# Feed-forward block: new split of the second matmul between the seven-product slab path and the plain path, with the phase table, slab pacing and last turn times retuned

A Trainium2 kernel in Tile, reviewed for correctness before it was run.

## The reference

~~~python
import math
import jax, jax.numpy as jnp
from jax import lax
import numpy as np
D_MODEL = 2048
BATCH = 1
SEQ = 256
DEPTH = 2
N_A_LAYERS = DEPTH // 2
N_B_LAYERS = DEPTH - N_A_LAYERS
MEM_LEN = 256
MEM_HEADS = 4
MEM_HEAD_DIM = 128
MEM_WIDTH = MEM_HEADS * MEM_HEAD_DIM
MIX_WIDTH = D_MODEL
POOL_WIDTH = MIX_WIDTH - MEM_WIDTH
POOL_WINDOWS = (2, 4, 8, 16)
N_POOL_GROUPS = len(POOL_WINDOWS)
POOL_GROUP = POOL_WIDTH // N_POOL_GROUPS
DIFF_HEAD_DIM = 64
DIFF_V_DIM = 2 * DIFF_HEAD_DIM
DIFF_HEADS = POOL_WIDTH // DIFF_V_DIM
DIFF_QK_WIDTH = DIFF_HEADS * DIFF_HEAD_DIM
DIFF_V_WIDTH = DIFF_HEADS * DIFF_V_DIM
KV_WIDTH = 2 * DIFF_QK_WIDTH + DIFF_V_WIDTH
ROPE_THETA = 500000.0
ROPE_DIM = DIFF_HEAD_DIM // 4
D_FF = 4 * D_MODEL
Q_BLOCK = 128
EPS = 1e-6
NEG_INF = -1e30
kernel_name = 'yoco_pool_diffattn_memory_hybrid'
def rms_norm(x, g):
    xf = x.astype(jnp.float32)
    y = xf * lax.rsqrt(jnp.mean(xf * xf, axis=-1, keepdims=True) + EPS)
    return (y * g.astype(jnp.float32)).astype(x.dtype)
def rope_tables(seq):
    pos = jnp.arange(seq, dtype=jnp.float32)
    inv = ROPE_THETA ** (-(jnp.arange(ROPE_DIM // 2, dtype=jnp.float32) * 2.0) / ROPE_DIM)
    ang = pos[:, None] * inv[None, :]
    return jnp.cos(ang), jnp.sin(ang)
def partial_rope(t, cos, sin):
    half = ROPE_DIM // 2
    c = cos[None, :, None, :].astype(t.dtype)
    s = sin[None, :, None, :].astype(t.dtype)
    r1, r2, rest = t[..., :half], t[..., half:ROPE_DIM], t[..., ROPE_DIM:]
    return jnp.concatenate([r1 * c - r2 * s, r1 * s + r2 * c, rest], axis=-1)
def causal_multiscale_pool(u):
    B, S, _ = u.shape
    groups = u.astype(jnp.float32).reshape(B, S, N_POOL_GROUPS, POOL_GROUP)
    csum = jnp.cumsum(groups, axis=1)
    t = jnp.arange(S)
    outs = []
    for g, w in enumerate(POOL_WINDOWS):
        cg = csum[:, :, g]
        lag = jnp.pad(cg, ((0, 0), (w, 0), (0, 0)))[:, :S]
        count = jnp.minimum(t + 1, w).astype(jnp.float32)[None, :, None]
        outs.append((cg - lag) / count)
    mean = jnp.stack(outs, axis=2)
    return (mean - groups).astype(u.dtype)
def memory_cross_attention(q, mem, mem_norm_g, w_mem_kv, mq_g, mk_g):
    B, S, _ = q.shape
    M = mem.shape[1]
    mkv = rms_norm(mem, mem_norm_g) @ w_mem_kv
    k = mkv[..., :MEM_WIDTH].reshape(B, M, MEM_HEADS, MEM_HEAD_DIM)
    v = mkv[..., MEM_WIDTH:].reshape(B, M, MEM_HEADS, MEM_HEAD_DIM)
    q = rms_norm(q.reshape(B, S, MEM_HEADS, MEM_HEAD_DIM), mq_g)
    k = rms_norm(k, mk_g)
    s = jnp.einsum('bqhd,bkhd->bhqk', q, k).astype(jnp.float32) * (MEM_HEAD_DIM ** -0.5)
    p = jax.nn.softmax(s, axis=-1).astype(v.dtype)
    o = jnp.einsum('bhqk,bkhd->bqhd', p, v)
    return o.reshape(B, S, MEM_WIDTH)
def differential_attention(q1, q2, k1, k2, v, lam):
    B, S, H, dk = q1.shape
    dv = v.shape[-1]
    nb = S // Q_BLOCK
    scale = dk ** -0.5
    key_pos = jnp.arange(S)
    def blockify(t):
        return t.reshape(B, nb, Q_BLOCK, H, dk).transpose(1, 0, 2, 3, 4)
    def one_block(args):
        q1b, q2b, start = args
        q_pos = start + jnp.arange(Q_BLOCK)
        mask = key_pos[None, :] <= q_pos[:, None]
        def probs(qb, k):
            s = jnp.einsum('bqhd,bkhd->bhqk', qb, k).astype(jnp.float32) * scale
            return jax.nn.softmax(jnp.where(mask, s, NEG_INF), axis=-1)
        a = probs(q1b, k1) - lam * probs(q2b, k2)
        return jnp.einsum('bhqk,bkhd->bqhd', a.astype(v.dtype), v)
    starts = jnp.arange(nb) * Q_BLOCK
    out = lax.map(one_block, (blockify(q1), blockify(q2), starts))
    return out.transpose(1, 0, 2, 3, 4).reshape(B, S, H, dv)
def shared_kv(x, kv_norm, w_kv, k_norm, cos, sin):
    B, S, _ = x.shape
    kv = rms_norm(x, kv_norm) @ w_kv
    k1 = kv[..., :DIFF_QK_WIDTH].reshape(B, S, DIFF_HEADS, DIFF_HEAD_DIM)
    k2 = kv[..., DIFF_QK_WIDTH:2 * DIFF_QK_WIDTH].reshape(B, S, DIFF_HEADS, DIFF_HEAD_DIM)
    v = kv[..., 2 * DIFF_QK_WIDTH:].reshape(B, S, DIFF_HEADS, DIFF_V_DIM)
    k1 = partial_rope(rms_norm(k1, k_norm), cos, sin)
    k2 = partial_rope(rms_norm(k2, k_norm), cos, sin)
    return k1, k2, v
def squared_relu_mlp(h, w1, w2):
    z = jax.nn.relu(h @ w1)
    return (z * z) @ w2
def setup_inputs(seed: int = 0) -> dict:
    key = jax.random.key(seed)
    ks = jax.random.split(key, 20)
    f32 = jnp.float32
    def nrm(k, shape, scale):
        return jax.random.normal(k, shape, f32) * scale
    def gain(k, shape, noise=0.02):
        return 1.0 + noise * jax.random.normal(k, shape, f32)
    return {
        'x': nrm(ks[0], (BATCH, SEQ, D_MODEL), 1.0),
        'mem': nrm(ks[1], (BATCH, MEM_LEN, D_MODEL), 1.0),
        'mix_norm': gain(ks[2], (DEPTH, D_MODEL)),
        'w_in': nrm(ks[3], (DEPTH, D_MODEL, MIX_WIDTH), D_MODEL ** -0.5),
        'w_out': nrm(ks[4], (DEPTH, MIX_WIDTH, D_MODEL), 0.5 * MIX_WIDTH ** -0.5),
        'mem_norm': gain(ks[5], (DEPTH, D_MODEL)),
        'w_mem_kv': nrm(ks[6], (DEPTH, D_MODEL, 2 * MEM_WIDTH), D_MODEL ** -0.5),
        'mem_q_norm': gain(ks[7], (DEPTH, MEM_HEAD_DIM)),
        'mem_k_norm': gain(ks[8], (DEPTH, MEM_HEAD_DIM)),
        'ffn_norm': gain(ks[9], (DEPTH, D_MODEL)),
        'w_ff1': nrm(ks[10], (DEPTH, D_MODEL, D_FF), D_MODEL ** -0.5),
        'w_ff2': nrm(ks[11], (DEPTH, D_FF, D_MODEL), 0.5 * D_FF ** -0.5),
        'pool_w': nrm(ks[12], (N_A_LAYERS, N_POOL_GROUPS, POOL_GROUP, POOL_GROUP), POOL_GROUP ** -0.5),
        'pool_scale': gain(ks[13], (N_A_LAYERS, POOL_WIDTH), 0.1),
        'kv_norm': gain(ks[14], (D_MODEL,)),
        'w_kv': nrm(ks[15], (D_MODEL, KV_WIDTH), D_MODEL ** -0.5),
        'k_norm': gain(ks[16], (DIFF_HEAD_DIM,)),
        'q_norm': gain(ks[17], (N_B_LAYERS, DIFF_HEAD_DIM)),
        'diff_lambda': nrm(ks[18], (N_B_LAYERS, 4, DIFF_HEAD_DIM), 0.1),
        'subln_norm': gain(ks[19], (N_B_LAYERS, DIFF_V_DIM)),
    }
def reference(x, mem, mix_norm, w_in, w_out, mem_norm, w_mem_kv, mem_q_norm, mem_k_norm,
              ffn_norm, w_ff1, w_ff2, pool_w, pool_scale, kv_norm, w_kv, k_norm, q_norm,
              diff_lambda, subln_norm):
    B, S, _ = x.shape
    cos, sin = rope_tables(S)
    sk1 = sk2 = sv = None
    for i in range(DEPTH):
        if i == N_A_LAYERS:
            sk1, sk2, sv = shared_kv(x, kv_norm, w_kv, k_norm, cos, sin)
        u = rms_norm(x, mix_norm[i]) @ w_in[i]
        if i < N_A_LAYERS:
            a = i
            pooled = causal_multiscale_pool(u[..., :POOL_WIDTH])
            token_out = jnp.einsum('bsgc,gcd->bsgd', pooled, pool_w[a]).reshape(B, S, POOL_WIDTH) * pool_scale[a]
            mem_q = u[..., POOL_WIDTH:]
        else:
            b = i - N_A_LAYERS
            lam_init = 0.8 - 0.6 * math.exp(-0.3 * i)
            q1 = u[..., :DIFF_QK_WIDTH].reshape(B, S, DIFF_HEADS, DIFF_HEAD_DIM)
            q2 = u[..., DIFF_QK_WIDTH:2 * DIFF_QK_WIDTH].reshape(B, S, DIFF_HEADS, DIFF_HEAD_DIM)
            q1 = partial_rope(rms_norm(q1, q_norm[b]), cos, sin)
            q2 = partial_rope(rms_norm(q2, q_norm[b]), cos, sin)
            lq = diff_lambda[b].astype(jnp.float32)
            lam = jnp.exp(jnp.sum(lq[0] * lq[1])) - jnp.exp(jnp.sum(lq[2] * lq[3])) + lam_init
            o = differential_attention(q1, q2, sk1, sk2, sv, lam)
            token_out = (rms_norm(o, subln_norm[b]) * (1.0 - lam_init)).reshape(B, S, DIFF_V_WIDTH)
            mem_q = u[..., 2 * DIFF_QK_WIDTH:]
        mem_out = memory_cross_attention(mem_q, mem, mem_norm[i], w_mem_kv[i], mem_q_norm[i], mem_k_norm[i])
        x = x + jnp.concatenate([token_out, mem_out], axis=-1) @ w_out[i]
        x = x + squared_relu_mlp(rms_norm(x, ffn_norm[i]), w_ff1[i], w_ff2[i])
    return x
_drawn_inputs = setup_inputs
def setup_inputs(seed=0):
    import zlib
    import numpy as np
    out = dict(_drawn_inputs(seed))
    spreads = {}
    factors = {'mix_norm': 6.318,
     'mem_norm': 8.0,
     'mem_q_norm': 8.0,
     'mem_k_norm': 8.0,
     'ffn_norm': 3.539,
     'kv_norm': 8.0,
     'k_norm': 8.0,
     'q_norm': 8.0,
     'subln_norm': 8.0}
    for name, (base, spread) in spreads.items():
        noise = np.random.default_rng([zlib.crc32(name.encode()), seed]).standard_normal(out[name].shape)
        drawn = base * np.exp(spread * noise) if base else spread * noise
        out[name] = __import__('jax').numpy.asarray(drawn.astype(out[name].dtype))
    for name, factor in factors.items():
        out[name] = (out[name] * factor).astype(out[name].dtype)
    return out
~~~

## The kernel before

This version passed the check below.

Parts that the change does not touch are left out, as marked.

~~~python
import math
from contextlib import ExitStack
import numpy as np
import concourse.bass as bass
import concourse.tile as tile
from concourse import mybir
from concourse._compat import with_exitstack
F32 = mybir.dt.float32
F32R = mybir.dt.float32r
BF16 = mybir.dt.bfloat16
AF = mybir.ActivationFunctionType
ALU = mybir.AluOpType
AX = mybir.AxisListType
PSUM = bass.MemoryType.PSUM
P = 128
T = 256
NK = 16
HEADS = 12
EPS = 1e-6
LAM_INIT = 0.8 - 0.6 * math.exp(-0.3)
NH = 725
NBLK = 5800
SLOTS, AHEAD, LOADS, KOFF, RAWS = 6, 3, 3, 2, 4
LAG = 4
CN = 0.5 ** (1.0 / 3.0)
LNC = math.log(CN)
G_MIX, G_MEM, G_FFN, G_KV = 0, 32, 64, 96
G_PS, G_MQ, G_MK, G_QN, G_KN, G_SUB = 112, 124, 126, 128, 129, 130
G_QR, G_KR = 131, 163
NPAR = 195
C_ID, C_MASK, C_COS, C_SIN, C_INV = 0, 128, 256, 288, 320
NCST = 336
NLAM = 256
WIN = (2, 4, 8, 16)
# ... lines 35 to 41 left out
class Plan:
# ... lines 43 to 48 left out
    def close(self):
        prep = []
        for job in self.jobs:
            if job[0] == "N" and job[1] // 2 in self.whole:
                if job[1] % 2:
                    continue
                job = ("R", job[1] // 2)
            if job[0] == "S" and job[2] == 0:
                prep.insert(max(0, len(prep) - KOFF), ("K", job[1]))
            prep.append(job)
# ... lines 59 to 62 left out
        for p in prep:
            if p[0] == "K":
                self.loads += [("S", p[1], 0), ("S", p[1], 1)]
            elif p[0] == "N" and p[1] % 2 == 0:
                self.loads.append(("N", p[1] // 2))
            elif p[0] == "R":
                self.loads.append(("N", p[1]))
            self.need[p] = len(self.loads) - 1
        rows = sorted(self.loads, key=lambda r: r[0] == "N" and 8 * r[1] + 8 > self.npos)
        self.row = {r: h for h, r in enumerate(rows)}
        of = {}
# ... lines 74 to 80 left out
class Feed:
    def __init__(self, tc, wst, wpool, rows, plan, dry):
# ... lines 83 to 90 left out
        self.extra = None
        self.more, self.lent, self.turn = [], {}, 0
        if not dry:
            self.hi = wpool.tile([P, SLOTS * 512], F32R, name="hi_ring")
            self.lo = wpool.tile([P, SLOTS * 512], F32R, name="lo_ring")
            self.busy = [False] * (SLOTS + 2)
            self.at = 0
    def load(self, upto):
        while self.lp < min(upto, len(self.plan.loads)):
# ... lines 100 to 102 left out
            if r[0] == "N":
                n = min(1024, (self.plan.npos - 8 * r[1]) * P)
                t = self.wpool.tile([P, 1024], F32, tag="raw", bufs=RAWS, name=f"raw{h}")
            else:
                self.turn += 1
                c = self.turn % (3 + len(self.more))
                if c > 2:
                    pool, tag = self.more[c - 3]
                    self.lent[r] = tag
                    t = pool.tile([P, 1024], F32, tag=tag, name=f"slab{h}")
                else:
                    t = self.rows.tile([P, 1024], F32, tag="rows", bufs=3, name=f"slab{h}")
                other = self.plan.row[("S", r[1], 1)]
            step = 512 if self.lp == 0 else 1024
            for c in range(0, n, step):
                m = min(step, n - c)
                self.nc.sync.dma_start(t[:, c : c + m], self.wst[h, :, c : c + m])
            if r[0] == "S" and r[2] == 0:
                self.nc.gpsimd.dma_start(
                    t[:, 512:1024], self.wst[other, :, 512:1024], accum_op=ALU.add
# ... lines 123 to 138 left out
    def _split(self, job, src, n):
# ... lines 140 to 143 left out
            hi, lo = self.hi[:, a * 512 : (a + n) * 512], self.lo[:, a * 512 : (a + n) * 512]
        else:
            c = (a - SLOTS) * 512
            hi, lo = (self.extra[:, b + c : b + c + n * 512] for b in (0, 1024))
        cast = self.nc.scalar.copy(hi, src)
        if self.pp < 2 or job[0] == "S" and job[2] == 0:
            self.tc.keep_in_program_order(cast)
        self.nc.vector.tensor_sub(lo, src, hi.bitcast(F32))
        self.split[job] = (hi, lo, range(a, a + n))
        return True
    def _prepare(self, p):
        sub, add = self.nc.vector.tensor_sub, self.nc.vector.tensor_add
        self.load(self.plan.need[p] + 1 + LOADS)
        if p[0] == "R":
            if not self._split(p, self.raw[("N", p[1])], 2):
                return False
            del self.raw[("N", p[1])]
            return True
        if p[0] == "N":
            r = ("N", p[1] // 2)
            c = p[1] % 2 * 512
            if not self._split(p, self.raw[r][:, c : c + 512], 1):
                return False
            if c:
                del self.raw[r]
            return True
        ra, rb = self.raw[("S", p[1], 0)], self.raw[("S", p[1], 1)]
        t = ra[:, 0:512]
        if p[0] == "K":
            return True
        src, n = ((ra, 2), (t, 1), (rb, 2), (rb, 2))[p[2]]
        if not self._split(p, src, n):
            return False
        if p[2] == 0:
            sub(t, t, ra[:, 512:1024])
        if p[2] == 2:
            two = rb.rearrange("p (a c) -> p a c", a=2)
            add(two, t.unsqueeze(1).to_broadcast([P, 2, 512]), two)
        if p[2] == 3:
            for r in (("S", p[1], 0), ("S", p[1], 1)):
                del self.raw[r]
                self.lent.pop(r, None)
        return True
    def fill(self, job):
        i = self.plan.where[job]
        while self.pp < min(i + 1 + AHEAD, len(self.plan.prep)):
            if not self._prepare(self.plan.prep[self.pp]):
                assert self.pp > i
                break
            self.pp += 1
    def free(self, job):
        for i in self.split.pop(job)[2]:
            self.busy[i] = False
    def skip(self, what):
        if self.dry:
            self.plan.entries.append(what)
        self.pos += what[4]
    def quad(self, what):
        job = ("N", self.pos // 4)
        if self.dry:
            self.plan.entries.append(what)
            if self.pos % 4 == 0:
                self.plan.jobs.append(job)
                if self.rows_whole:
                    self.plan.whole.add(self.pos // 8)
            return Nothing(), Nothing()
        if self.pos // 8 in self.plan.whole:
            job = ("R", self.pos // 8)
            if self.pos % 8 == 0:
                self.fill(job)
            c = self.pos // 4 % 2 * 512
            return tuple(x[:, c : c + 512] for x in self.split[job][:2])
        if self.pos % 4 == 0:
            self.fill(job)
        return self.split[job][:2]
    def block(self, what):
        hi, lo = self.quad(what)
        s = slice(self.pos % 4 * P, self.pos % 4 * P + P)
        return hi[:, s], lo[:, s]
    def used(self, n=1):
        self.pos += n
        if self.dry:
            self.plan.npos = self.pos
        elif (self.pos - 1) // 8 in self.plan.whole:
            if self.pos % 8 == 0:
                self.free(("R", self.pos // 8 - 1))
        elif self.pos % 4 == 0:
            self.free(("N", self.pos // 4 - 1))
    def slab(self, rows):
        if self.dry:
            self.plan.slabs.append(rows)
        self.slab_no += 1
        return self.slab_no - 1
    def job(self, n, j):
        job = ("S", n, j)
        if self.dry:
            self.plan.jobs.append(job)
            return Nothing(), Nothing()
        self.fill(job)
        return self.split[job][:2]
    def job_used(self, n, j):
        if not self.dry:
            self.free(("S", n, j))
STEPS = (1, 2, 3, 4, 6, 7, 8, 10)
NB = 26
PHASES = (
    ("A", 0, 2), ("B", 0, 6), ("A", 2, 11), ("B", 6, 16), ("A", 11, 21), ("B", 16, 26), ("A", 21, 32)
)
LAST = len(PHASES) - 1
def ffn_plan(tiles):
    ready = {}
    for t, what in enumerate(tiles):
        if what[0] == "f" and what[1] % 2:
            ready[what[1] // 2] = t + LAG
    jobs = [(p, i, j) for p, (_, a, b) in enumerate(PHASES) for i in range(a, b) for j in range(4)]
    items = []
    turns = {}
    phase = since = 0
    for t, what in enumerate(tiles):
        room = 2 if phase == 0 or since < 2 else 4
        if room == 4 and since % 2 and what[0] == "f":
            room = 5
        since += 1
        first = len(items)
        while jobs and room and ready[jobs[0][1]] <= t and jobs[0][0] == phase:
            items.append(("s", *jobs.pop(0)))
            room -= 1
            if not jobs or jobs[0][0] != phase:
                items.append(("end", phase))
                if PHASES[phase][2] == NB:
                    turns = {60 + h: h for h in range(4)}
                phase += 1
                since = 0
                break
        if t in turns:
            assert len(items) - first > 2
            items.insert(first + 2, ("turn", turns[t]))
        items.append(what)
    assert not jobs
    return items
class Halves:
    def __init__(self, parts, n=NK // 2):
        self.parts = parts
        self.n = n
    def __getitem__(self, key):
        p, k, *rest = key
        n = self.n
        if isinstance(k, slice):
            h = k.start // n
            k = slice(k.start - n * h, k.stop - n * h)
        else:
            h, k = divmod(k, n)
        return self.parts[h][(p, k, *rest)]
@with_exitstack
def trunk(ctx: ExitStack, tc: tile.TileContext, *args):
    plan = Plan()
    none = Nothing()
    program(none, none, plan, True, *[none] * len(args))
    plan.close()
    program(ctx, tc, plan, False, *args)
    return plan.order
def program(ctx, tc, plan, dry, xT, memT, par, lam, cst, wst, yT):
    nc = tc.nc
    cp = ctx.enter_context(tc.tile_pool(name="cp", bufs=1))
    sp = ctx.enter_context(tc.tile_pool(name="sp", bufs=1))
    wp = ctx.enter_context(tc.tile_pool(name="wp", bufs=1))
    tp = ctx.enter_context(tc.tile_pool(name="tp", bufs=1))
    vp = ctx.enter_context(tc.tile_pool(name="vp", bufs=1))
    pp = ctx.enter_context(tc.tile_pool(name="pp", bufs=1, space=PSUM))
    dp = ctx.enter_context(tc.tile_pool(name="dp", bufs=1, space=bass.MemoryType.DRAM))
    nc.scalar.preload_act_table_set("natural_log_exp_and_others")
    feed = Feed(tc, wst, wp, tp, plan, dry)
    acc = {}
    pend = {}
    now = [0]
    def at(d, fn, rank=0):
        pend.setdefault(now[0] + d, []).append((rank, fn))
    def tick():
        now[0] += 1
        for _, fn in sorted(pend.pop(now[0], []), key=lambda r: r[0]):
            fn()
    def flush():
        while pend:
            tick()
    def vt(name):
        return vp.tile([P, T], F32, tag="v", bufs=6, name=name)
    def bk(tag, name, shape=(P, 512)):
        return pp.tile(list(shape), F32, tag=tag, bufs=1, name=name)
    turnm = [0]
    def mmt(name):
        turnm[0] += 1
        return bk(f"m{(turnm[0] - 1) % 3}", name)
    def stt(out, a, s, b, op0, op1, **kw):
        nc.vector.scalar_tensor_tensor(out=out, in0=a, scalar=s, in1=b, op0=op0, op1=op1, **kw)
    param = cp.tile([P, NPAR], F32, name="param")
    const = cp.tile([P, NCST - P], F32, name="const")
    def in_halves(name):
        return Halves(
            [sp.tile([P, NK // 2, 512], F32R, tag=f"S2{i}", name=f"{name}{i}") for i in "ab"]
        )
    memraw = sp.tile([P, NK, T], F32, tag="S1", name="memraw")
    def resid_part(i, name):
        return sp.tile([P, 4, T], F32, tag=f"resid{i}", name=name)
    resid = Halves([resid_part(i, f"resid{i}") for i in "abcd"], 4)
    gmem = cp.tile([P, NK], F32, name="gmem")
    nc.scalar.dma_start(gmem, par[:, G_MEM : G_MEM + NK])
    def load_mem(k, n):
        nc.sync.dma_start(memraw[:, k : k + n, :], memT[:, k : k + n, :])
    def load_x(k, n):
        nc.sync.dma_start(resid[:, k : k + n, :], xT[:, k : k + n, :])
    load_mem(0, 1)
    if not dry:
        feed.load(1)
    load_mem(1, 1)
    if not dry:
        feed.load(2)
    load_mem(2, 2)
    if not dry:
        feed.load(3)
    nc.sync.dma_start(param, par)
    load_mem(4, 1)
    if not dry:
        feed.load(4)
    load_mem(5, 2)
    ident = const[:, C_ID : C_ID + P]
    ones_d = cp.tile([P, P], F32, name="ones_d")
    ones_h = cp.tile([P, 2], F32, name="ones_h")
    eps = cp.tile([P, 1], F32, name="eps")
    lnc = cp.tile([P, 1], F32, name="lnc")
    nc.vector.memset(ones_d, 1.0 / 2048)
    ones_r = cp.tile([P, P], F32R, name="ones_r")
# ... lines 375 to 378 left out
    warm = pp.tile([P, P], F32, tag="st", bufs=1, name="warm")
# ... lines 380 to 393 left out
    def rough(lns, n):
        w = [cp.tile([P, 16], F32, tag="w8", bufs=8, name="rc")[:, :n] for _ in range(2)]
# ... lines 396 to 399 left out
    def rsqrt_cols(out, v, h=None):
# ... lines 401 to 403 left out
        w = [cp.tile([P, 16], F32, tag="w8", bufs=8, name="rc")[:, :n] for _ in range(2)]
# ... lines 405 to 407 left out
    def stat(name):
        return pp.tile([P, T], F32, tag="st", bufs=1, name=name)
# ... lines 410 to 415 left out
    def a_part(ps, w, l, n, ks, xs, first=True, last=True):
        ks = list(ks)
        i = 0
        while i < len(ks):
# ... lines 420 to 424 left out
            for j, k, hi, lo in two:
                nc.tensor.matmul(ps, hi, xs[:, k, :], start=first and j == 0, stop=False)
            for j, k, hi, lo in two:
                nc.tensor.matmul(
                    ps[:, T : 2 * T], lo, xs[:, k, 0:T], start=False,
                    stop=last and j == len(ks) - 1,
                )
            if feed.pos % 4 == 0:
# ... lines 433 to 442 left out
    def wide_step(ps, what, xs, k, i=None, w_first=False):
# ... lines 444 to 449 left out
        for t, j in steps:
            a, b = ((xh[t], hi), (xl[t], hi), (xh[t], lo))[j]
            if not w_first:
                a, b = ((xl[t], hi), (xh[t], hi), (xh[t], lo))[j]
            nc.tensor.matmul(ps[t], a, b, start=i == 0 and j == 0, stop=i == NK - 1 and j == 2)
        feed.used(4)
        tick()
    def b_tile(ps, w, l, c, xs):
# ... lines 458 to 465 left out
        for t in range(2):
            for k, (hi, lo) in zip(last, quads):
                xh, xl = (xs[:, k, o + t * P : o + t * P + P] for o in (0, T))
                for j, (a, b) in enumerate(((xl, hi), (xh, hi), (xh, lo))):
                    nc.tensor.matmul(ps[t], a, b, start=False, stop=k == NK - 1 and j == 2)
        for k in last:
            feed.used(4)
            tick()
    def rstd_from(name):
        st = stat("st_" + name)
        parts = tp.tile([P, 2, T], F32R, tag="rowsq", bufs=1, name="parts")
# ... lines 477 to 479 left out
        r = vp.tile([P, T], F32, tag="r_" + name, name="r_" + name)
        rsqrt(r, st)
        return r
    def columns(name):
# ... lines 484 to 489 left out
        v = cp.tile([P, 2], F32, tag="m2", bufs=12, name="cv")
        nc.vector.tensor_scalar_add(v, st[:, 0:4].rearrange("p (a b) -> p a b", b=2)[:, :, 0], EPS)
        col = cp.tile([P, 2], F32, tag="c_" + name, name="c_" + name)
        rsqrt_cols(col, v)
        col2 = cp.tile([P, 2], F32, tag="d_" + name, name="d_" + name)
        nc.vector.tensor_mul(col2, col, col)
        return col, col2
    def key_rows(ps, cols, d):
        n = 512 // d
        raw = tp.tile([P, 2, 512], F32, tag="rows", bufs=3, name="krow")
        v = vp.tile([P, 2, n], F32, tag="w16", bufs=6, name="kv")
        for t in range(2):
            nc.scalar.activation(raw[:, t, :], ps[t], AF.Copy, scale=cols[0][:, t : t + 1])
            sq = tp.tile([P, 512], F32, tag="rowsq", bufs=1, name="ksq")
# ... lines 504 to 509 left out
        y = vp.tile([P, 2 * n], F32, tag="w16", bufs=6, name="ky")
# ... lines 511 to 516 left out
    def query_rows(ps, cols, d):
        raw = tp.tile([P, 2, 512], F32, tag="rows", bufs=3, name="qrow")
        n = 512 // d
        v = vp.tile([P, 2 * n], F32, tag="w16", bufs=6, name="qv")
        for t in range(2):
            nc.scalar.copy(raw[:, t, :], ps[t])
            sq = tp.tile([P, 512], F32, tag="rowsq", bufs=1, name="qsq")
# ... lines 524 to 533 left out
    def query_scale(v, cols):
        n = v.shape[-1] // 2
        y = vp.tile([P, 2 * n], F32, tag="y16", bufs=3, name="qy")
# ... lines 537 to 542 left out
    def rope(raw, tabs):
        rows = raw.rearrange("p t (h d) -> p t h d", d=64)
        c, s = (x.rearrange("p (t d) -> p t d", t=2).unsqueeze(2) for x in tabs)
        a = cp.tile([P, 2, 8, 16], F32, tag="rope_a", bufs=1, name="ra")
        b = vp.tile([P, 2, 8, 16], F32, tag="rope_b", bufs=1, name="rb")
# ... lines 548 to 555 left out
    def rope_tables(g, name):
        tabs = []
        for i, c in enumerate((C_COS, C_SIN)):
            t = cp.tile([P, 32], F32, name=f"{name}{i}")
# ... lines 560 to 583 left out
    def mem_query(src, gq, cols):
        q = [vp.tile([P, T], F32R, tag="v", bufs=6, name=f"mq{i}") for i in range(2)]
# ... lines 586 to 589 left out
        y = cp.tile([P, 2], F32, tag="m2", bufs=12, name="mq_y")
# ... lines 591 to 599 left out
        def root(st):
            v2 = cp.tile([P, 2], F32, tag="m2", bufs=12, name="mq_v")
# ... lines 602 to 610 left out
    def mem_head(q, y, k, v, e, pT, out, lag, tag, o_tag):
        def scores():
# ... lines 613 to 619 left out
            m = cp.tile([P, 2], F32, tag="m2", bufs=12, name="mm_max")
            nc.vector.tensor_reduce(out=m, in_=s, axis=AX.X, op=ALU.max, negate=True)
            nc.vector.tensor_mul(m, m, y)
            z = cp.tile([P, 2], F32, tag="m2", bufs=12, name="mm_sum")
# ... lines 624 to 628 left out
            def norm():
                zr = cp.tile([P, 2], F32, tag="m2", bufs=12, name="mm_rec")
# ... lines 631 to 638 left out
            at(2, norm)
        def turn():
            t4 = bk("t", "mt", (P, 2, T))
            for mb in range(2):
# ... lines 643 to 648 left out
        def pv():
            o = bk(o_tag, "mo", (P, T))
            for mb in range(2):
                for a, b in pairs:
                    nc.tensor.matmul(
                        o, v(mb)[a], pT[:, b, mb, :],
                        start=mb + a + b == 0, stop=mb == 1 and a == 1,
                    )
            nc.scalar.copy(out[:, 0:T], o)
            nc.vector.tensor_sub(out[:, T : 2 * T], o, out[:, 0:T].bitcast(F32))
        at(lag, scores, 3)
        at(lag + 4, turn, 2)
        at(lag + 8, pv, 1)
    def mem_gain(l):
        g = cp.tile([P, 1], F32, tag=f"mqg{l}", name=f"mqg{l}")
        nc.vector.tensor_scalar_mul(g, gcol(G_MQ + l), 128.0 ** -0.5)
        return g
    def add_square(key, src, first, act=False):
        if first:
            acc[key] = vp.tile([P, T], F32, tag="acc", bufs=1, name="acc")
# ... lines 669 to 676 left out
    def later_square(n):
        if n == 0:
            acc["x"] = vp.tile([P, T], F32, tag="acc", bufs=1, name="acc")
# ... lines 680 to 692 left out
    def ffn(l, xs, tag, done):
        if l:
            za = in_halves("za1")
        else:
            za = sp.tile([P, NK, 512], F32R, tag="S1", name="za0")
        zb = sp.tile([P, NK, 512], F32R, tag=tag, name=f"zb{l}")
        room = sp.tile([P, 4096], F32, tag="big", name=f"room{l}")
        feed.extra = None if dry else sp.tile([P, 2048], F32R, tag="half", name=f"slot{l}")
        feed.rows_whole = True
        pairs = [room[:, 1024 * j : 1024 * j + 1024] for j in range(3)]
        douts = [room[:, 3072 + 512 * j : 3584 + 512 * j] for j in range(2)]
        r2, r2c = [], []
        banks = []
        downs = [0]
        spots = [x[:, 2 * j : 2 * j + 2, :] for x in (za, zb) for j in range(8)]
        kept = dp.tile([P, NK, T], F32, tag="kept", name=f"kept{l}")
# ... lines 709 to 721 left out
        def left(i, what):
            due[i].remove(what)
            if what in "AB" and not {"A", "B"} & set(due[i]):
                spare.append(sat.pop(i))
            if not due[i]:
# ... lines 727 to 735 left out
        def convert(i, late):
# ... lines 737 to 747 left out
            def high():
                zat[i] = take()
                due[i] = ["A"] + (["B"] if i < NB else ["N"] * 8)
                nc.scalar.copy(zs(i)[:, :, 0:T], u)
            def low():
# ... lines 753 to 797 left out
        def down_tile(q, n, ps):
            ks = list(range(2 * NB, 4 * NK))
            if l == 1 and q == 3 and n == 7:
                narrow(ps, "w_ff2", n, ks[:-4], z)
                end = mmt("end")
# ... lines 803 to 811 left out
                tick()
                for i in range(NB, 32):
                    left(i, "N")
                rest = douts[(downs[0] + 1) % 2][:, 0:T]
# ... lines 816 to 819 left out
            narrow(ps, "w_ff2", n, ks, z)
            for i in range(NB, 32):
                left(i, "N")
            dout = douts[downs[0] % 2]
# ... lines 824 to 828 left out
                    done(n)
            at(1, add)
        def bank():
            return pp.tile([P, 512], F32, tag="st", bufs=1, name="x_bank")
        def slab_jobs(p, i):
            half, begin, end = PHASES[p]
            n = feed.slab(
                [
                    [("w_ff2", l, 2 * i + k, c + 2 * (half == "A"), 4) for c in range(2)]
                    for k in range(2)
                ]
            )
            def plain(c, t):
                zk = zs(i)[:, c, :]
                return zk[:, t * P : t * P + P], zk[:, T + t * P : T + t * P + P]
            def summed(c):
                return sit(i)[:, c * P : c * P + P], sit(i)[:, 512 + c * P : 512 + c * P + P]
            sides = (
                ((0, lambda: plain(0, 0)), (1, lambda: summed(0))),
                ((2, lambda: summed(3)),),
                ((3, lambda: plain(1, 0)), (4, lambda: summed(1))),
                ((5, lambda: plain(1, 1)), (6, lambda: summed(2))),
            )
            def run(j):
                hi, lo = feed.job(n, j)
                for c, (p, a) in enumerate(sides[j]):
                    s = slice(512 * c, 512 * c + 512)
                    (ah, al), ps = a(), banks[p]
                    nc.tensor.matmul(ps, al, hi[:, s], start=i == begin, stop=False)
                    nc.tensor.matmul(ps, ah, hi[:, s], start=False, stop=False)
                    nc.tensor.matmul(ps, ah, lo[:, s], start=False, stop=i == end - 1)
                feed.job_used(n, j)
                if j == 3:
                    left(i, half)
            return run
        def open_banks():
            ms = [f"m{(turnm[0] + i) % 3}" for i in range(3)]
            for p, tag in enumerate((*ms, "n0", "n1", "o", "t")):
                banks.append(bk(tag, f"p{p}"))
        part, turns, fetched = {}, [], []
        def finish_banks(p):
            half, begin, end = PHASES[p]
            p1, p7, p6, p2, p3, p4, p5 = banks
            banks.clear()
            if p == LAST:
                upp, low = (
                    tp.tile([P, 2, 512], F32, tag="rows", bufs=3, name=f"c_{x}") for x in "ab"
                )
                x0, x2 = upp[:, 0, :], upp[:, 1, :]
            else:
                low = room[:, 3072:4096].rearrange("p (a c) -> p a c", a=2)
                x0 = tp.tile([P, 512], F32, tag="acc2", bufs=1, name="c_x")
                x2 = tp.tile([P, 512], F32, tag="rowsq", bufs=1, name="c_y")
            x3, x1 = low[:, 0, :], low[:, 1, :]
            corners = ((x0, x2), (x3, x1))
            add, sub = nc.vector.tensor_add, nc.vector.tensor_sub
            nc.scalar.copy(x0, p1)
            nc.scalar.copy(x1, p5)
            sub(x2, x0, p6)
            add(x3, x2, p7)
            add(x0, x0, p2)
            add(x2, x2, x1)
            add(x2, x2, p3)
            add(x1, x1, x3)
            add(x3, x3, p4)
            whole = end == (32 if half == "A" else NB)
            sides = ((x0, 0), (x2, 1), (low, slice(2, 4)))
            old = part.pop(half, None) if p < LAST else None
            def scale():
                for side, t in ((x0, 0), (x2, 0), (low, 1)):
                    grown = nc.scalar.activation(
                        side, side, AF.Copy, scale=r2c[0][:, t : t + 1]
                    )
                    if not dry:
                        tc.keep_in_program_order(grown)
            def gather():
                for side, c in sides:
                    nc.gpsimd.dma_start(side, old[:, c, :], accum_op=ALU.add)
            def park():
                for side, c in sides:
                    nc.sync.dma_start(part[half][:, c, :], side)
            def turn(h):
                c = 2 * h + 8 * (half == "A")
                t4 = bk(("t", "o", "n0", "n1")[h] if half == "A" else "st", "ct", (P, 2, T))
                for e in range(2):
                    n = (2 * h + e) // 4
                    w = (2 * h + e) % 4 * P
                    for t in range(2):
                        nc.tensor.transpose(
                            t4[:, e, t * P : t * P + P], corners[t][n][:, w : w + P], ident
                        )
                sums = nc.vector.tensor_add(resid[:, c : c + 2, :], resid[:, c : c + 2, :], t4)
                if not dry:
                    tc.keep_in_program_order(sums)
                if half == "A":
                    done(c)
                    done(c + 1)
            if p == LAST:
                for t, side in enumerate((upp, low)):
                    stt(
                        side, side, r2c[0][:, t : t + 1], fetched[t].bitcast(F32),
                        ALU.mult, ALU.add,
                    )
                for h in range(4):
                    at(7 + h, lambda h=h: turn(h))
                return
            if old is not None:
                at(10, gather)
            if not whole:
                part[half] = dp.tile([P, 4, 512], F32, tag=f"part{half}{begin}", name=f"part{l}{p}")
                at(6 if old is None else 17, park)
                if p == LAST - 2:
                    at(15, scale)
                return
            at(15, scale)
            turns.append(turn)
        tiles = [("f", j) for j in range(4 * NK)] + [("d", 3, n) for n in range(8)]
        items = ffn_plan(tiles)
        ups = items.index(("d", 3, 0))
        while items[ups - 1][0] != "f":
            ups -= 1
        runs = {}
        ends = [None]
        def go(some):
            for at_, what in some:
                if what[0] == "s":
                    p, i, j = what[1:]
                    if not banks:
                        open_banks()
                    if (p, i) not in runs:
                        runs[p, i] = slab_jobs(p, i)
                    runs[p, i](j)
                    if at_ < first_down and at_ >= ups:
                        tick()
                    if (p, i, j) == (LAST - 1, NB - 2, 3):
                        feed.more = feed.more[2:]
                    if (p, i, j) == (LAST, 23, 3):
                        reload("ab")
                    if (p, i, j) == (LAST, 28, 3):
                        feed.more = []
                        for t in range(2):
                            fetched.append(spots[take()])
                            nc.sync.dma_start(
                                fetched[t].bitcast(F32), part["A"][:, 2 * t : 2 * t + 2, :]
                            )
                    if (p, i, j) == (LAST, 31, 1):
                        reload("cd")
                    continue
                if what[0] == "turn":
                    turns[0](what[1])
                    continue
                if what[0] == "end":
                    finish_banks(what[1])
                    ends[0] = True
                    continue
                if at_ == len(items) - 3:
                    feed.extra = None
                ps = bank() if banks or ends[0] else mmt("ff")
                ends[0] = None
                if what[0] == "f":
                    up_tile(what[1], ps)
                else:
                    feed.rows_whole = False
                    down_tile(*what[1:], ps)
        first_down = items.index(("d", 3, 0))
        items = list(enumerate(items))
        go(items[:ups])
        def last():
            go(items[ups:])
            feed.rows_whole = False
        return last, first_down - ups + 4 * (32 - NB)
    big = sp.tile([P, 4096], F32, tag="big", name="big0")
    half = sp.tile([P, 2048], F32R, tag="half", name="half0")
    ups = [big[:, i * 816 : i * 816 + 816].rearrange("p (c t) -> p c t", c=3) for i in range(2)]
    sbs = [
        big[:, 1632 + i * 816 : 1632 + i * 816 + 816].rearrange("p (c t) -> p c t", c=3)
        for i in range(2)
    ]
    ebuf = big[:, 3264:3776].rearrange("p (a t) -> p a t", a=2)
    for u in ups:
        nc.vector.memset(u[:, :, 0:16], 0.0)
    mems = sp.tile([P, NK, 512], F32R, tag="S0", name="mems0")
    xs = in_halves("xs0")
    def mem_chunk(k):
        split_gain(mems[:, k, :], memraw[:, k, :], gmem[:, k : k + 1])
    def x_chunk(k):
        split_gain(xs[:, k, :], resid[:, k, :], gcol(G_MIX + k))
    def two_squares(key, src, k):
        two = src[:, k : k + 2, :].rearrange("p a t -> p (a t)")
        if k == 0:
            acc[key] = tp.tile([P, 2 * T], F32, tag="acc2", bufs=1, name="acc2")
            nc.scalar.activation(acc[key], two, AF.Square)
            return
        sq = tp.tile([P, 512], F32, tag="rowsq", bufs=1, name="sq2")
        nc.scalar.activation(sq, two, AF.Square)
        nc.vector.tensor_add(acc[key], acc[key], sq)
        if k == NK - 2:
            both, acc[key] = acc[key], vp.tile([P, T], F32, tag="acc", bufs=1, name="acc")
            nc.vector.tensor_add(acc[key], both[:, 0:T], both[:, T : 2 * T])
    mem_chunk(0)
    kps = [mmt("mk0") for _ in range(2)]
    vps = [bk(f"n{i}", "mv0") for i in range(2)]
    mem_c = []
    for k in range(NK):
        if 1 <= k < NK - 1:
            mem_chunk(k + 1)
        if k % 2 == 0 and k + 7 < NK:
            load_mem(k + 7, min(2, NK - k - 7))
        if k % 2 == 1:
            load_x(k - 1, 2)
        if k == 11:
            nc.sync.dma_start(const[:, 0:P], cst[:, 0:P])
            nc.sync.dma_start(const[:, P:], cst[:, 2 * P :])
        if k % 2 == 0 and k >= 2:
            two_squares("mem", memraw, k - 2)
        if k >= 6:
# ... lines 1045 to 1051 left out
    pooled = sp.tile([P, NK, 512], F32R, tag="S1", name="pooled")
# ... lines 1053 to 1057 left out
    mv = [tp.tile([P, 2, 512], F32R, tag="rows", bufs=3, name="mv0"), pooled[:, 12:14, :]]
# ... lines 1059 to 1062 left out
    cat = sp.tile([P, NK, 512], F32R, tag="S0", name="cat0")
# ... lines 1064 to 1066 left out
    ld = cp.tile([P, 2], F32, tag="m2", bufs=12, name="ld")
# ... lines 1068 to 1071 left out
    le = cp.tile([P, 2], F32, tag="m2", bufs=12, name="le")
    nc.scalar.activation(le, ld, AF.Exp)
    nlam = cp.tile([P, 1], F32, name="nlam")
# ... lines 1075 to 1090 left out
    mq0 = [
        tp.tile([P, 4, T], F32R, tag="rows", bufs=3, name="mq0"),
# ... lines 1093 to 1179 left out
    def mem_again(p):
        mraw[p] = wp.tile([P, 4, T], F32, tag="raw", bufs=RAWS, name="memraw1")
        nc.sync.dma_start(mraw[p], memT[:, 4 * p : 4 * p + 4, :])
    def mem_ring(k):
        if k == 0:
            mraw["ring"] = sp.tile([P, 4, 512], F32R, tag="half", name="mring")
# ... lines 1186 to 1195 left out
    x_mx = sp.tile([P, NK, 512], F32R, tag="S0", name="x_mx")
# ... lines 1197 to 1200 left out
    kv = sp.tile([P, 4096], F32, tag="big", name="big1")
# ... lines 1202 to 1219 left out
    mv1 = tp.tile([P, 2, 512], F32, tag="rows", bufs=3, name="mv1")
    for t in range(2):
        nc.scalar.activation(mv1[:, t, :], vps[t], AF.Copy, scale=mem_c[0][:, t : t + 1])
    cat1 = sp.tile([P, NK, 512], F32R, tag="S1", name="cat1")
# ... lines 1224 to 1235 left out
    qcol = cp.tile([P, 1], F32, name="qcol")
# ... lines 1237 to 1258 left out
    att = sp.tile([P, 4096], F32, tag="S2a", name="att")
# ... lines 1260 to 1267 left out
    mkv = sp.tile([P, 2, 2, 1024], F32R, tag="S2b", name="mkv")
    pT1 = []
    def split_mem(i, src):
# ... lines 1271 to 1274 left out
        if i:
            pT1.append(tp.tile([P, 2, 2, T], F32R, tag="rows", bufs=3, name="pT1"))
# ... lines 1277 to 1281 left out
    qodd = sp.tile([P, 4, 512], F32R, tag="half", name="qodd")
# ... lines 1283 to 1290 left out
    def turn_queries(rows, i, block, spot):
# ... lines 1292 to 1308 left out
        both = wp.tile([P, 2, 512], F32R, tag="raw", bufs=RAWS, name="both")
# ... lines 1310 to 1316 left out
    gsub = cp.tile([P, 1], F32, name="gsub")
    nc.vector.tensor_scalar_mul(gsub, gcol(G_SUB), 1.0 - LAM_INIT)
    idb = cp.tile([P, P], BF16, name="idb")
    nc.vector.tensor_copy(idb, ident)
    mkb = cp.tile([P, P], BF16, name="mkb")
# ... lines 1322 to 1324 left out
    def diff_head(h, q, y, lag):
# ... lines 1326 to 1328 left out
        ez = vp.tile([P, 2], F32, tag="m4", bufs=6, name="ez")
        def scores():
# ... lines 1331 to 1344 left out
            mx = vp.tile([P, 4], F32, tag="m4", bufs=6, name="mx")
            z = vp.tile([P, 4], F32, tag="m4", bufs=6, name="z")
# ... lines 1347 to 1357 left out
            def norm():
                z0, z1 = (z.rearrange("p (t m) -> p t m", m=2)[:, :, m] for m in range(2))
                zr = cp.tile([P, 2], F32, tag="m2", bufs=12, name="zr")
                nc.vector.reciprocal(zr, z1)
                zl = cp.tile([P, 2], F32, tag="m2", bufs=12, name="zl")
# ... lines 1363 to 1366 left out
            at(1, norm)
        def turn():
            dt = bk("t", "dt")
            sums = held.pop("sums", None)
# ... lines 1371 to 1377 left out
        def pv():
# ... lines 1379 to 1383 left out
            ss = cp.tile([P, 2], F32, tag="m2", bufs=12, name="o_ss")
# ... lines 1385 to 1393 left out
            def norm():
                v = cp.tile([P, 2], F32, tag="m2", bufs=12, name="o_v")
                stt(v, ss, 1.0 / P, ez, ALU.mult, ALU.add)
                yo = cp.tile([P, 2], F32, tag="m2", bufs=12, name="o_y")
# ... lines 1398 to 1408 left out
        at(lag, scores, 0)
        at(lag + 4, turn, -1)
        at(lag + 8, pv, -2)
        at(lag + 12, back, -1.5)
# ... lines 1413 to 1439 left out
    fx1 = sp.tile([P, NK, 512], F32R, tag="S0", name="fx1")
# ... lines 1441 to 1495 left out
def kernel(**inputs):
# ... lines 1497 to 1509 left out
    args = [
        nc.dram_tensor(n, v.shape, mybir.dt.from_np(v.dtype), kind="ExternalInput").ap()
        for n, v in arrays.items()
    ]
    args.append(nc.dram_tensor("in_w", (NH, P, 1024), F32, kind="ExternalInput").ap())
    args.append(nc.dram_tensor("out_y", (P, NK, T), F32, kind="ExternalOutput").ap())
# ... lines 1516 to 1535 left out
~~~

## The change

The change moves two more pairs of contraction blocks of the lower output half from the slab path to the plain down tiles, by setting `NB` to 24. It redraws `PHASES` to match. It paces slab jobs evenly at four per tile instead of alternating four and five. The transposes after the last phase start two ticks earlier, since the longer down tiles now leave ticks at the end.

~~~diff
--- before.py
+++ after.py
@@ -244,11 +244,11 @@
     def job_used(self, n, j):
         if not self.dry:
             self.free(("S", n, j))
 STEPS = (1, 2, 3, 4, 6, 7, 8, 10)
-NB = 26
+NB = 24
 PHASES = (
-    ("A", 0, 2), ("B", 0, 6), ("A", 2, 11), ("B", 6, 16), ("A", 11, 21), ("B", 16, 26), ("A", 21, 32)
+    ("A", 0, 2), ("B", 0, 5), ("A", 2, 10), ("B", 5, 16), ("A", 10, 20), ("B", 16, 24), ("A", 20, 32)
 )
 LAST = len(PHASES) - 1
 def ffn_plan(tiles):
     ready = {}
@@ -260,10 +260,8 @@
     turns = {}
     phase = since = 0
     for t, what in enumerate(tiles):
         room = 2 if phase == 0 or since < 2 else 4
-        if room == 4 and since % 2 and what[0] == "f":
-            room = 5
         since += 1
         first = len(items)
         while jobs and room and ready[jobs[0][1]] <= t and jobs[0][0] == phase:
             items.append(("s", *jobs.pop(0)))
@@ -929,9 +927,9 @@
                         side, side, r2c[0][:, t : t + 1], fetched[t].bitcast(F32),
                         ALU.mult, ALU.add,
                     )
                 for h in range(4):
-                    at(7 + h, lambda h=h: turn(h))
+                    at(5 + h, lambda h=h: turn(h))
                 return
             if old is not None:
                 at(10, gather)
             if not whole:
~~~

## The check

The check is the build for the chip, then a run in the instruction-level simulator with its race detector on. The run must end, and the outputs must be finite and agree with the reference within bounds. The ways it can end:

A. it passes
B. a data race: two accesses to the same memory (SBUF, PSUM or DRAM) that nothing orders, a PSUM bank conflict among them
C. a semaphore race: a wait that different increments can meet, or an increment or clear that is not ordered with a wait and can change what the wait sees
D. deadlock or hang: instructions wait on each other for ever, whether the build finds the cycle, the simulator stops, or the run times out
E. NaN or inf turns up in an output or on the way
F. wrong values: finite, but they differ from the reference by more than the check allows
G. a read of memory that was never written or still holds another tile's data, or an access out of bounds
H. the build refuses the kernel: no space, an operand or instruction that the hardware rules do not allow, or a check of the builder such as low-precision accumulation
I. the chip stops the program with an error

## The review, before the run

**Block counts.** A slab holds 16 blocks. Per layer there are now 32 + 24 slabs, and the down tiles use 8 × (64 − 48) = 128 blocks. Over both layers, slabs take 1792 blocks and the plain stream takes 4008, so the sum is still 5800. Rows are 224 + 501 = 725, which equals `NH`. The shift of 32 blocks per layer keeps `pos % 8`, so whole rows stay aligned. The returned `4 * (32 - NB)` is 32, which fits eight tiles of four quads. Safe.

**Phase table.** A covers 0–2–10–20–32 and B covers 0–5–16–24, with no gap or overlap. Only phase 5 ends at `NB`, so `turns` is set once. Safe.

**Plan, tile by tile.** Slab i is ready at t = 2i + 5. Phase 0 takes two jobs per tile; every later phase takes two jobs on each of its first two tiles, then four per tile.
- Phase ends fall at t = 8, 14, 23, 35, 46 and 55.
- Phase 6 then runs slab 20 at t = 56–57, slab 21 at 58, slab 22 at 59, slab 23 at 60, and slab 31 at 68.
- `assert not jobs` holds.
- The turns at t = 60..63 each see four jobs, so `assert len(items) - first > 2` holds.

**Spots for z and sums.** Assuming `take` serves both from the 16 spots, the peak is eight pairs (10–17 near t = 37, 20–27 near t = 57), the last of them still without its sums, so 15 spots. The old plan peaked at seven pairs. It fits, with one spot to spare. At `(LAST, 28, 3)` there are 8 z and 3 sums held, plus 2 fetched, which makes 13. This is tight, and `take` is not shown.

**PSUM.** The seven banks are opened and cleared as before. The B turns use `st`. The last A turns use `t`, `o`, `n0` and `n1` after `finish_banks` has read them, and tracked tile accesses order these. Moving to `at(5 + h)` leaves 16 ticks of down tiles after the end, of which 8 are used. Safe.

**Partials in DRAM.** The nearest ends of phases that share staging are six tiles apart. The park after phase 1 comes 6 ticks after its end, and the later ones 17 ticks after theirs. Safe.

**Residual parts: the place that deserves the least trust.** The residual is saved to `kept`. `reload("ab")` and `reload("cd")` bring it back. `feed.more` appears to lend the four `resid` slots, each 4 × 256 = 1024 columns, to slab loads through `pool.tile([P, 1024], F32, tag=tag, ...)`. The two-step shrink of `feed.more` fits this, although the bodies are not shown.

The B turns run `tensor_add(resid[:, c : c + 2, :], resid[:, c : c + 2, :], t4)` with c = 2h. Turn 0 therefore reads and writes part a, and it must follow `reload("ab")`. That reload hangs on the fixed test `(p, i, j) == (LAST, 23, 3)`.

- **Before:** phase 6 began at slab 21. Tile 59 had room 5, so it ran slab 23 and one job of slab 24. The reload came at t = 59 and turn 0 at t = 60.
- **After:** phase 6 begins at slab 20 and tile 59 runs slab 22. Tile 60 holds (23,0), (23,1), turn 0, (23,2), (23,3), because of `items.insert(first + 2, ...)`. Turn 0 is emitted before the reload.

`resid.parts[0]` then still names the old tile, which slabs have followed in the single slot of that tag since early in the layer. The old tile cannot be released until turn 0 has used it. The first slab tile lent that slot waits for the release. Turn 0 waits for the transposes of phase 5's corners, which need slabs that went through that slot. The waits form a cycle, and the build finds it while giving out slots.

If the hidden code had already put a fresh tile in `parts[0]`, turn 0 would read it unwritten. Even without either failure, the later reload would discard turn 0's sum. No reading of the visible order is correct.

Turns 1–3 come after the reload. Dropping a and b at `(LAST-1, NB-2, 3)` still precedes the reload by enough slabs.

Chances: A 5%, B 3%, C 1%, D 68%, E 2%, F 7%, G 8%, H 5%, I 1%.

Forecast: D

## The result

The version deadlocked.

~~~text
DeadlockException: Deadlock detected!
Tile slab99_2822 (needed by I-2823, InstDMACopy from kernel.py::119) is waiting for a slot of tag 'resida' of pool 'sp' (bufs=1); all of that tag's slots are held by resida_81.
Tile slab119_3324 (needed by I-3325, InstDMACopy from kernel.py::119) is waiting for a slot of tag 'residb' of pool 'sp' (bufs=1); all of that tag's slots are held by slab100_2873.
Tile slab120_3330 (needed by I-3331, InstDMACopy from kernel.py::119) is waiting for a slot of tag 'residc' of pool 'sp' (bufs=1); all of that tag's slots are held by slab105_2974.
Tile slab123_3407 (needed by I-3408, InstDMACopy from kernel.py::119) is waiting for a slot of tag 'residd' of pool 'sp' (bufs=1); all of that tag's slots are held by slab106_3010.
Tile cat1_8748 (needed by I-9849, InstMemset from kernel.py::1288) is waiting for a slot of tag 'S1' of pool 'sp' (bufs=1); all of that tag's slots are held by za0_2624.
Tile slab124_3413 (needed by I-3414, InstDMACopy from kernel.py::119) is waiting for a slot of tag 'rows' of pool 'tp' (bufs=3); all of that tag's slots are held by slab111_3104, slab112_3152, slab115_3223.
Tile raw118_3322 (needed by I-3323, InstDMACopy from kernel.py::119) is waiting for a slot of tag 'raw' of pool 'wp' (bufs=4); all of that tag's slots are held by raw109_3071, raw113_3182, raw114_3221, raw117_3257.
If the tiles on a line above must be live at the same time, raise bufs= for their tag or give some of them another tag.
  line 1514, in kernel: with tile.TileContext(nc) as tc:
~~~

## The repair

A later version passed the same check. Against the failing version:

~~~diff
--- before.py
+++ after.py
@@ -922,19 +922,19 @@
                     done(c)
                     done(c + 1)
             if p == LAST:
                 for t, side in enumerate((upp, low)):
                     stt(
                         side, side, r2c[0][:, t : t + 1], fetched[t].bitcast(F32),
                         ALU.mult, ALU.add,
                     )
                 for h in range(4):
-                    at(5 + h, lambda h=h: turn(h))
+                    at(7 + h, lambda h=h: turn(h))
                 return
             if old is not None:
                 at(10, gather)
             if not whole:
                 part[half] = dp.tile([P, 4, 512], F32, tag=f"part{half}{begin}", name=f"part{l}{p}")
                 at(6 if old is None else 17, park)
                 if p == LAST - 2:
                     at(15, scale)
                 return
@@ -954,19 +954,19 @@
                     if not banks:
                         open_banks()
                     if (p, i) not in runs:
                         runs[p, i] = slab_jobs(p, i)
                     runs[p, i](j)
                     if at_ < first_down and at_ >= ups:
                         tick()
                     if (p, i, j) == (LAST - 1, NB - 2, 3):
                         feed.more = feed.more[2:]
-                    if (p, i, j) == (LAST, 23, 3):
+                    if (p, i, j) == (LAST, 22, 3):
                         reload("ab")
                     if (p, i, j) == (LAST, 28, 3):
                         feed.more = []
                         for t in range(2):
                             fetched.append(spots[take()])
                             nc.sync.dma_start(
                                 fetched[t].bitcast(F32), part["A"][:, 2 * t : 2 * t + 2, :]
                             )
                     if (p, i, j) == (LAST, 31, 1):
~~~

## Which parts matter

Each of these was run through the same check:

- only the part of the repair at lines 931 to 931 (from `at(5 + h, lambda h=h: turn(h))`) of the failing version: deadlocked, as before
- only the part of the repair at lines 963 to 963 (from `if (p, i, j) == (LAST, 23, 3):`) of the failing version: passed the check

## Why

**The fault.** `NB = 24`, the redrawn `PHASES` and the dropped `room = 5` line move the last phase's slabs against the tiles. `if (p, i, j) == (LAST, 23, 3):` was not moved with them.

Counting through `ffn_plan`, with `ready` for slab i at t = 2i + 5:
- **Passing version:** phase 5 ends at t = 55. Phase 6 starts with slab 21 and runs slab 21 at t = 56–57, slab 22 at 58, and slab 23 plus one job of slab 24 at 59. `reload("ab")` is emitted at t = 59.
- **Failing version:** phase 5 again ends at t = 55. Phase 6 starts with slab 20 and runs slab 20 at 56–57, 21 at 58, 22 at 59, 23 at 60.

In both, `turns = {60 + h: h for h in range(4)}` puts turn 0 at t = 60, after two jobs. In the failing version tile 60 therefore reads (23,0), (23,1), turn 0, (23,2), (23,3), and only then `reload("ab")`.

**The wait.** In code order: `resida_81` is written first, then `slab99` is to take the same one-slot tag, then comes turn 0, then the reload.

Turn 0 has c = 0, and `tensor_add(resid[:, c : c + 2, :], ...)` reads and writes part a. With no reload yet, that is still `resida_81`. A tile is released only after all its accessors, so `resida_81` keeps the slot until turn 0. `slab99` stands earlier in the code and needs that slot.

Turn 0 needs the transposes of phase 5's `corners`. Those come from banks whose tags have `bufs=1`, so all earlier phases must have finished, and with them the slab that `slab99` carries. The waits close.

**The message agrees.** Of the four `resid` tags only `resida` is still held by its original tile. `residb`, `residc` and `residd` are held by slabs (`slab100`, `slab105`, `slab106`). With c = 2h, turns 0 and 1 touch part a and turns 2 and 3 touch part b. Turns 1–3 come after the reload, so they do not hold the old tiles, and no B turn touches c or d. The remaining lines fit a stall at `slab99`: `fill` works through `plan.prep` in order, so later slabs and raw rows can pile up behind it. `cat1` waits for `za0`, which this feed-forward block still needs.

**The repair.** The runs decide. The change to `(LAST, 22, 3)` alone passed. Slab 22's last job is at t = 59, so the reload again precedes turn 0 and the release of `resida_81` no longer waits for turn 0. This is a cure: the add now goes to the reloaded residual, and the values passed.

The change from `at(5 + h, ...)` back to `at(7 + h, ...)` alone deadlocked as before, and the version without it passed. It has nothing to do with the fault. The other parts of the change (block split, phases, even pacing) stand in the passing version.

**Not settled.** The bodies of `reload` and the code that fills `feed.more` are left out. That the four tags are lent to slabs is read from the tile names in the message. That `reload` fetches parts into new tiles is inferred from the helper `resid_part` and from slabs holding the other three tags. The exact chain from turn 0 back to `slab99` is an inference from bank and slab order, not printed by the tool.

## On a chip

The build stops while giving out slots, so no program reaches a chip. The order would still be wrong with a spare slot: turn 0's sum would go into the old residual tile, and the later reload would drop it. That rests on the inferred reading of `reload`, whose body is left out, and is not run.

## The review in hindsight

The review forecast D and named the cause. The deciding step was to recompute the emission order around one fixed test: "Tile 60 holds (23,0), (23,1), turn 0, (23,2), (23,3)", and set it beside the old order, where the reload came at t = 59. It then tied turn 0 to part a and to the one-slot tag lent to slabs, which is what the tool printed for `resida`.

One phrase is loose: "which slabs have followed in the single slot of that tag since early in the layer". No slab ever got that slot; `slab99`, the first, is the waiter. The next two sentences of the review state it correctly; "slabs that went through that slot" after them repeats the slip.

Its judgement that `at(5 + h)` was safe, and that the spots and phases fit, is supported by the run of the reload line alone, which passed with all of these in place.

## What to carry to other kernels

When a schedule table is redrawn, list every trigger that names a fixed index or a fixed tile number and recompute which comes first. Here one event was keyed to a slab number and its consumer to a tile number, and only one of them moved. Where a tag has one slot and a tile is lent out between two lives of a buffer, check that every late use comes after the new tile is made; a single stray use of the old tile holds the slot and stalls the borrowers that come before it in the code.
